# A change to a kernel

A Trainium2 kernel in raw Bass. Each change is traced through the code before it is run; then its result is given, and at the end why.

## The inputs

From the reference program:

~~~python
D_MODEL = 1024
BATCH = 1
SEQ = 128
DEPTH = 1
DEC_BATCH = 1
DEC_SEQ = 512
PAST_LEN = 128
GRID_W = 64
GLA_HEADS = 4
GLA_DK = D_MODEL // 16
GLA_DV = D_MODEL // 8
GLA_WIDTH = GLA_HEADS * GLA_DV
GATE_RANK = 16
GATE_NORM = 16.0
CHUNK = 64
POOL_WINDOWS = (2, 4, 8, 16)
POOL_GROUPS = 4
POOL_WIDTH = D_MODEL // 2
POOL_GC = POOL_WIDTH // POOL_GROUPS
MIX_WIDTH = GLA_WIDTH + POOL_WIDTH
N_EXPERTS = 16
CAPACITY_FACTOR = 2
D_FF_EXPERT = ((8 * D_MODEL // 3 + 127) // 128) * 128
SPLITS = (GLA_HEADS * GLA_DK, GLA_HEADS * GLA_DK, GLA_WIDTH, GLA_WIDTH, GATE_RANK, GATE_RANK, POOL_WIDTH)
IN_COLS = sum(SPLITS)
EPS = 1e-6
kernel_name = "hybrid_gla_pool_ecmoe_diffusion_step"
_drawn_inputs = setup_inputs
def setup_inputs(seed: int = 0) -> dict:
    key = jax.random.key(seed)
    ks = jax.random.split(key, 24)
    f32 = jnp.float32
    D = D_MODEL
    nrm = lambda k, shape, s: jax.random.normal(k, shape, f32) * s
    st_shape = (DEC_BATCH, DEPTH, GLA_HEADS, GLA_DK, GLA_DV)
    return {
        "x_prompt": nrm(ks[0], (BATCH, SEQ, D), 1.0),
        "x_sample": nrm(ks[1], (DEC_BATCH, DEC_SEQ, D), 1.0),
        "state_gla_fwd": nrm(ks[2], st_shape, 1.0),
        "state_gla_bwd": nrm(ks[3], st_shape, 1.0),
        "c": nrm(ks[4], (DEC_BATCH, D), 1.0),
        "c_ctx": nrm(ks[5], (D,), 1.0),
        "norm_mix_g": 1.0 + nrm(ks[6], (DEPTH, D), 0.02),
        "w_ada": nrm(ks[7], (DEPTH, D, 6 * D), 0.5 * D ** -0.5),
        "b_ada": nrm(ks[8], (DEPTH, 6 * D), 0.02),
        "w_in": nrm(ks[9], (DEPTH, D, IN_COLS), D ** -0.5),
        "w_a_up_f": nrm(ks[10], (DEPTH, GATE_RANK, GLA_HEADS * GLA_DK), GATE_RANK ** -0.5),
        "b_a_f": nrm(ks[11], (DEPTH, GLA_HEADS * GLA_DK), 0.1),
        "w_a_up_b": nrm(ks[12], (DEPTH, GATE_RANK, GLA_HEADS * GLA_DK), GATE_RANK ** -0.5),
        "b_a_b": nrm(ks[13], (DEPTH, GLA_HEADS * GLA_DK), 0.1),
        "gla_norm_g": 1.0 + nrm(ks[14], (DEPTH, GLA_DV), 0.02),
        "w_pool": nrm(ks[15], (DEPTH, POOL_GROUPS, POOL_GC, POOL_GC), POOL_GC ** -0.5),
        "pool_scale": 1.0 + nrm(ks[16], (DEPTH, POOL_WIDTH), 0.1),
        "w_out": nrm(ks[17], (DEPTH, MIX_WIDTH, D), MIX_WIDTH ** -0.5),
        "norm_ffn_g": 1.0 + nrm(ks[18], (DEPTH, D), 0.02),
        "w_router": nrm(ks[19], (DEPTH, D, N_EXPERTS), D ** -0.5),
        "w_e_gate": nrm(ks[20], (DEPTH, N_EXPERTS, D, D_FF_EXPERT), D ** -0.5),
        "w_e_up": nrm(ks[21], (DEPTH, N_EXPERTS, D, D_FF_EXPERT), D ** -0.5),
        "w_e_down": nrm(ks[22], (DEPTH, N_EXPERTS, D_FF_EXPERT, D), D_FF_EXPERT ** -0.5),
        "final_norm_g": 1.0 + nrm(ks[23], (D,), 0.02),
    }
def setup_inputs(seed=0):
    import zlib
    import numpy as np
    out = dict(_drawn_inputs(seed))
    spreads = {}
    factors = {'state_gla_fwd': 8.0,
     'state_gla_bwd': 8.0,
     'gla_norm_g': 8.0,
     'norm_ffn_g': 8.0,
     'final_norm_g': 2.905}
    for name, (base, spread) in spreads.items():
        noise = np.random.default_rng([zlib.crc32(name.encode()), seed]).standard_normal(out[name].shape)
        drawn = base * np.exp(spread * noise) if base else spread * noise
        out[name] = __import__('jax').numpy.asarray(drawn.astype(out[name].dtype))
    for name, factor in factors.items():
        out[name] = (out[name] * factor).astype(out[name].dtype)
    return out
~~~

## The kernel

This version passes the check below. Parts that the changes do not touch are left out, as marked.

~~~python
from contextlib import ExitStack
import concourse.bass as bass
from concourse import mybir
F32 = mybir.dt.float32
F32R = mybir.dt.float32r
U32 = mybir.dt.uint32
ALU = mybir.AluOpType
ACT = mybir.ActivationFunctionType
AX_X = mybir.AxisListType.X
P = 128
D = 1024
KD = D // P
L_LAT, L_CTX = 512, 128
T_LAT = L_LAT // P
TILES = T_LAT + 1
NTOK = L_LAT + L_CTX
LAT, CTX = 0, 1
HEADS, DK, DV, CHUNK = 4, 64, 128, 64
# ... lines 19 to 22 left out
EXPERTS = 16
FF = 2816
CAP_LAT, CAP_CTX = 2 * L_LAT // EXPERTS, 2 * L_CTX // EXPERTS
SLOTS = CAP_LAT + CAP_CTX
EPS = 1e-6
UNIT = 2048
RING = 11
PRE_RING = 3
SPLIT = 3
# ... lines 32 to 39 left out
PRE = [("ada", b, kh) for b in range(ADA_FIRST) for kh in range(2)]
WIN_BLOCKS = (0, 512, 1568, 1024)
# ... lines 42 to 60 left out
K_ID, K_TRIF, K_TRIB, K_POOL, K_COLS = 0, 128, 256, 384, 384 + 8 * 128
# ... lines 62 to 76 left out
    before = [q for q in range(j - 1, j - 5, -1) if q >= 0 and split_slot(q) == split_slot(j)]
# ... lines 78 to 84 left out
def build(nc, x_prompt, x_sample, state_fwd, state_bwd, c, c_ctx, norm_mix_g, w_ada, b_ada, w_in,
# ... lines 86 to 89 left out
    with ctx:
        base = (nc.sbuf_base + 63) // 64 * 64
        KB = 1024
# ... lines 93 to 95 left out
        SPL = RAW + RING * UNIT * 4
        DR = SPL + 2 * SPLIT * UNIT * 4
        EX = DR + 40 * KB
        def at(name, shape, dt, offset):
            return nc.alloc_sbuf_tensor_at(name, shape, dt, offset=offset)
# ... lines 101 to 117 left out
        modT = keep("modT", [P, 48, 2])
        modP = keep("modP", [P, 4, 2])
        scaleA = keep("scaleA", [P, KD, 2])
        scaleF = keep("scaleF", [P, KD, 2])
        eps = keep("eps", [P, 1])
        ss = keep("ss", [P, 20])
        rstd = keep("rstd", [P, 20])
# ... lines 125 to 141 left out
        S = at("S", [P, 24, HP, DV], F32, ST)
# ... lines 143 to 152 left out
        attn = at("attn", [P, TILES, HEADS, P], F32, HT + 10 * KB)
        eb = at("eb", [P, 2, 4, P], F32, HT + 20 * KB)
        enb = at("enb", [P, 2, 4, P], F32, HT + 24 * KB)
        kint = at("kint", [P, 2, 4, P], F32, HT + 28 * KB)
        kstT = at("kstT", [P, 2, 4, P], F32, HT + 32 * KB)
        kst = at("kst", [P, 2, 4, P], F32, HT + 36 * KB)
        on = at("on", [P, TILES, HEADS, P], F32, HT + 20 * KB)
        pT = at("pT", [P, 4, NTOK], F32, HT + 30 * KB)
        ojunk = at("ojunk", [P, P], F32, DR)
        wtmp = at("wtmp", [P, 512], F32, EX + K_POOL * 4)
        junk2 = at("junk2", [P, D], F32, EX + K_COLS * 4)
        xn2 = at("xn2", [P, TILES, D], F32, HT)
        xT = at("xT", [P, KD, P], F32, HT + 20 * KB)
        w_hix = at("w_hix", [P, UNIT], F32R, HT + 24 * KB)
        w_lox = at("w_lox", [P, UNIT], F32R, HT + 32 * KB)
        wrtS = at("wrtS", [P, 2, KD, EXPERTS], F32, wza_at)
# ... lines 169 to 182 stand in the diff
        prT = at("prT", [EXPERTS, NTOK], F32, ST + 20 * KB)
        pr = at("pr", [P, TILES, EXPERTS], F32, tk)
        prm = at("prm", [P, TILES], F32, tk + 320)
        prs = at("prs", [P, TILES], F32, tk + 352)
        gv = at("gv", [EXPERTS, SLOTS], F32, tk + 384)
        gi = at("gi", [EXPERTS, SLOTS], U32, tk + 704)
        gif = at("gif", [EXPERTS, SLOTS], F32, tk + 1024)
        gateT = at("gateT", [SLOTS, EXPERTS], F32, tk + 1344)
        idxT = at("idxT", [SLOTS, EXPERTS], U32, tk + 1408)
# ... lines 192 to 194 left out
        brow = at("brow", [2, EXPERTS], F32, tk + 1568)
        acc_sb = at("acc_sb", [P, TILES, D], F32, HT)
        fin_g = at("fin_g", [P, D], F32, HT + 20 * KB)
        fjunk = at("fjunk", [P, D], F32, HT + 24 * KB)
        ident = const[:, K_ID:K_ID + P]
# ... lines 200 to 203 left out
        bank = [ctx.enter_context(nc.psum_tensor(f"bank{n}", [P, 512], F32)) for n in range(8)]
# ... lines 205 to 220 left out
        xs_dram = nc.dram_tensor("xs_dram", (NTOK, D), F32).ap()
        xn2_dram = nc.dram_tensor("xn2_dram", (NTOK, D), F32).ap()
        acc_dram = nc.dram_tensor("acc_dram", (NTOK, D), F32).ap()
        def sem(name):
            return ctx.enter_context(nc.semaphore(name))
        vec_in, const_in = map(sem, ("vec_in", "const_in"))
        x_in = [sem(f"x_in{t}") for t in range(TILES)]
        small_in, up_in, state_in, xs_out, x_back, fin_in = map(sem, ("small_in", "up_in", "state_in", "xs_out", "x_back", "fin_in"))
        raw_full = [sem(f"raw_full{n}") for n in range(RING)]
        acc_out, xn2_out, xg_in, scattered, fin_n, out_done = map(sem, (
            "acc_out", "xn2_out", "xg_in", "scattered", "fin_n", "out_done"))
        acc_back = [sem(f"acc_back{t}") for t in range(TILES)]
# ... lines 233 to 238 stand in the diff
        mod_row, mod_ps, mod_done, gate_ps, gate_sb, gatef_sb = map(sem, ("mod_row", "mod_ps", "mod_done", "gate_ps", "gate_sb", "gatef_sb"))
        xT_ps, hl_done, hc_done, h_hi, h_lo = map(sem, ("xT_ps", "hl_done", "hc_done", "h_hi", "h_lo"))
        wza_h, wza_l, za_ps, za_sb = map(sem, ("wza_h", "wza_l", "za_ps", "za_sb"))
        la_ps, la_abs, la_exp, la_min, la_ln, la_done = map(sem, ("la_ps", "la_abs", "la_exp", "la_min", "la_ln", "la_done"))
        win_ps, evac_act, evac_dve = map(sem, ("win_ps", "evac_act", "evac_dve"))
        g_s1, g_exp, g_kst, g_attn, g_kstT, g_mask, g_kcopy, g_kv, g_kvs = map(sem, (
            "g_s1", "g_exp", "g_kst", "g_attn", "g_kstT", "g_mask", "g_kcopy", "g_kv", "g_kvs"))
        scan_done, o_ps, o_sq, o_rt, o_n = map(sem, ("scan_done", "o_ps", "o_sq", "o_rt", "o_n"))
        p_ps, p_sb, m_ps, m_hi, m_lo = map(sem, ("p_ps", "p_sb", "m_ps", "m_hi", "m_lo"))
        wo_ps, wo_ev, x2_sq, x2_rt, x2_n = map(sem, ("wo_ps", "wo_ev", "x2_sq", "x2_rt", "x2_n"))
# ... lines 249 to 255 stand in the diff
            "silu_done", "hid_done", "hidT_ps", "hidT_h", "hidT_l", "y_done", "gate_set"))
        y_free = sem("y_free")
        f_sq, f_rt, f_done = map(sem, ("f_sq", "f_rt", "f_done"))
        def rows(ap):
            return ap.rearrange("(k p) n -> p k n", p=P)
        def pre_source(n):
            kind, b, kh = PRE[n]
            if kind == "ada":
                w, c0 = w_ada[0], b * 512
            elif kind == "win":
                w, c0 = w_in[0], WIN_BLOCKS[b]
            else:
                w, c0 = w_out[0], b * 512
            return rows(w[kh * 512:(kh + 1) * 512, c0:c0 + 512])
        def expert_source(e, first, kind, g, h):
# ... lines 271 to 293 left out
        def tile_rows(dram, s):
            lo, hi = (0, L_LAT) if s == LAT else (L_LAT, NTOK)
# ... lines 296 to 298 left out
        def _(sp):
            def load(dst, src, done):
                sp.dma_start(dst, src).then_inc(done, 16)
# ... lines 302 to 306 left out
            for n in range(NPRE):
# ... lines 308 to 312 left out
                if n == WOUT0:
                    sp.wait_ge(g_s1, TILES)
                    sp.dma_start(gate_f[:, :], b_ada[0:1, 5 * D:6 * D].broadcast_to([SLOTS, D])).then_inc(gate_bias, 16)
                if n == FRONT - 1:
                    load(wza[:, :, :], rows(w_in[0, :, 1536:1568]), small_in)
                    load(wpool[:, :, :], w_pool[0].rearrange("g c d -> c g d"), small_in)
                    load(wrt[:, :, :], rows(w_router[0]), small_in)
            def expert_load(u, j, e, first):
                kind, g, h = u
                parts, _ = unit_shape(kind, g)
                load(raw[:, raw_slot(j), :].rearrange("p (k n) -> p k n", k=parts),
                     expert_source(e, first, kind, g, h), raw_full[raw_slot(j)])
            def fill(j):
                n = j + LEAD
                if EXP_SLOTS[n % RING] < PRE_RING and n < RING:
                    sp.wait_ge(lo_done, pre_last(EXP_SLOTS[n]) + 1)
                elif n == PRE_RING:
                    sp.wait_ge(wo_ps, 2 * T_LAT)
# ... lines 331 to 337 stand in the diff
                    sp.wait_ge(acc_out, 16 * TILES)
                elif n == 6:
                    sp.wait_ge(xg_in, 16)
# ... lines 341 to 348 left out
            with sp.Fori(0, EXPERTS - 2) as i:
# ... lines 350 to 352 left out
            for j in range(len(LAST)):
                sp.wait_ge(lo_done, unit(j - RING, EXPERTS - 1) + 1)
                expert_load(LAST[j], j, EXPERTS - 1, 0)
            sp.wait_ge(lo_done, unit(len(LAST), EXPERTS - 1))
            sp.dma_start(fin_g[:, :], final_norm_g.unsqueeze(0).broadcast_to([P, D])).then_inc(fin_in, 16)
            sp.wait_ge(scattered, 16 * EXPERTS)
# ... lines 359 to 366 left out
        def _(pool):
# ... lines 368 to 372 left out
            nc.gpsimd.memset(eps[:, :], EPS).then_inc(cleared, 1)
# ... lines 374 to 387 left out
            pool.dma_start(tile_rows(xs_dram, LAT), x_all[:, 0:T_LAT, :]).then_inc(xs_out, 16)
# ... lines 389 to 404 left out
            pool.dma_start(x2[:, 0:T_LAT, :], tile_rows(xs_dram, LAT)).then_inc(x_back, 16)
            pool.dma_start(x2[:, T_LAT, :], x_prompt[0]).then_inc(x_back, 16)
            for t in range(TILES):
                tok = slice(t * P, (t + 1) * P)
                pool.wait_ge(wo_ev, 2 * t + 2)
                pool.dma_start(acc_dram[tok, :], x2[:, t, :]).then_inc(acc_out, 16)
# ... lines 411 to 420 stand in the diff
                    pool.wait_ge(xe_ps, 2 * i + 2)
                    pool.wait_ge(xg_in, 16 * i + 16)
                    nc.gpsimd.tensor_copy(idx_g[:, :], idxT[:, bass.ds(i + 1, 1)]).then_inc(pool_step, 1)
# ... lines 424 to 432 left out
                nc.gpsimd.indirect_dma_start(
                    out=acc_dram[:, :], out_offset=bass.IndirectOffsetOnAxis(ap=idx_s[:, 0:1], axis=0),
                    in_=yrow[:, :], in_offset=None,
                    compute_op=ALU.add).then_inc(scattered, 16)
# ... lines 437 to 444 left out
        def _(act):
# ... lines 446 to 455 left out
            def high(u):
# ... lines 457 to 459 left out
                hi = w_hi[:, u % SPLIT, :] if pre_split(u) < SPLIT else w_hix[:, :]
                nc.scalar.copy(hi, raw[:, pre_slot(u), :]).then_inc(hi_done, 1)
# ... lines 462 to 464 left out
            nc.scalar.copy(vecT[:, :], bank[7][:, 0:V_ROWS]).then_inc(vecT_sb, 1)
# ... lines 466 to 468 left out
            nc.scalar.copy(cond[:, :, 0:2], silu_c[:, :].rearrange("p (s k) -> p k s", s=2)).then_inc(cond_hi, 1)
            def square(t):
# ... lines 471 to 473 left out
                nc.scalar.activation(rstd[:, t:t + 1], ss[:, t:t + 1], ACT.Sqrt, bias=eps[:, :], scale=1.0 / D).then_inc(x_rt, 1)
            def turned(t):
# ... lines 476 to 478 left out
                nc.scalar.copy(hT[:, 0:4, t * P:(t + 1) * P], bank[2 * (t % 2)][:, :].rearrange("p (k n) -> p k n", k=4)).then_inc(xT_act, 1)
            def mod_rows(b):
# ... lines 481 to 483 left out
                nc.scalar.copy(modrow[:, b % 2, :], ada_bank(b)[0:4, :]).then_inc(mod_row, 1)
# ... lines 485 to 507 left out
            nc.scalar.copy(wza_hi[:, :, 0:2 * RANK], wza[:, :, :]).then_inc(wza_h, 1)
            mod_rows(3)
            for k in range(KD):
                act.wait_ge(hl_done, k + 1)
                act.wait_ge(hc_done, k + 1)
                nc.scalar.copy(hT_hi[:, k, :], hT[:, k, :]).then_inc(h_hi, 1)
# ... lines 514 to 545 left out
            for t in range(TILES):
# ... lines 547 to 551 left out
                nc.scalar.copy(kst[:, t % 2], bank[6][:, :].rearrange("p (c t) -> p c t", c=4)).then_inc(g_kcopy, 1)
# ... lines 553 to 557 left out
                for ch in range(2):
                    act.wait_ge(g_kv, 2 * t + ch + 1)
                    kv = bank[7 - ch][:, :].rearrange("p (a h v) -> p a h v", a=2, h=HP)
                    for direction in range(2):
                        slot = state_slot(t, ch, direction, False)
                        nc.scalar.copy(S[:, slot], kv[:, direction]).then_inc(g_kvs, 1)
                high(ADA0 + 4 + 2 * t)
            for t in range(TILES):
                act.wait_ge(p_ps, t + 1)
                nc.scalar.copy(pT[:, :, t * P:(t + 1) * P], bank[5 + t % 2][:, :].rearrange("p (g t) -> p g t", g=4)).then_inc(p_sb, 1)
# ... lines 568 to 576 left out
            nc.scalar.activation(rstd[:, :], ss[:, :], ACT.Sqrt, bias=eps[:, :], scale=1.0 / DV).then_inc(o_rt, 1)
            for q in range(4):
                act.wait_ge(gate_ps, q + 1)
                nc.scalar.copy(gate_a[:, q // 2, q % 2 * 512:q % 2 * 512 + 512], bank[5 + q % 2][:, :]).then_inc(gate_sb, 1)
# ... lines 581 to 591 left out
            def square_row(t):
# ... lines 593 to 595 left out
                nc.scalar.activation(rstd[:, t:t + 1], ss[:, t:t + 1], ACT.Sqrt, bias=eps[:, :], scale=1.0 / D).then_inc(x2_rt, 1)
            def turned_row(t, q):
# ... lines 598 to 600 left out
                nc.scalar.copy(xT[:, 4 * q:4 * q + 4, :], bank[4 + q][:, :].rearrange("p (k n) -> p k n", k=4)).then_inc(xt_act, 1)
# ... lines 602 to 605 left out
            for t in range(1, T_LAT):
                turned_row(t - 1, 0)
                square_row(t)
            for t in range(T_LAT - 1):
# ... lines 610 to 615 stand in the diff
            turned_row(T_LAT, 0)
            turned_row(T_LAT, 1)
            exps(T_LAT)
            for h in range(2):
                act.wait_ge(grow_ps, h + 1)
                nc.scalar.copy(gate_row[:, h, :], bank[2 + h][0:2, :]).then_inc(grow_sb, 1)
            def high_of(j, i):
                act.wait_ge(raw_full[raw_slot(j)], raw_need(j, i))
                act.wait_ge(unit_used, unit(slot_free(j), i) + 1)
                nc.scalar.copy(hi_slot(j), raw[:, raw_slot(j), :]).then_inc(hi_done, 1)
            def high_first(j):
                act.wait_ge(raw_full[raw_slot(j)], raw_need(j, 0))
                if j < -1:
                    act.wait_ge(unit_used, [u for u in range(NPRE) if pre_split(u) == split_slot(j)][-1] + 1)
                else:
                    act.wait_ge(grow_ps, 2)
# ... lines 632 to 638 stand in the diff
                nc.scalar.activation(sg[:, g % 2, 0:w], bank[g % 2][0:SLOTS, 0:w], ACT.Silu).then_inc(silu_done, 1)
# ... lines 640 to 646 stand in the diff
                        hidden_high(j // 6, i)
                    if j in (7, 13, 19, 25):
                        silu(j // 6, j - 4, i)
                    if j == 27:
                        hidden_high(4, i)
                    if j == 28:
                        if not last:
                            act.wait_ge(unit_used, unit(25, i) + 1)
                            rows_high(i + 1)
# ... lines 656 to 658 left out
                    if j == 34:
                        silu(0, 31, i)
                    high_of(j, i)
                if last:
# ... lines 663 to 669 stand in the diff
            high_of(2, 0)
            with act.Fori(0, EXPERTS - 1) as i:
                expert(i, False)
            expert(EXPERTS - 1, True)
            act.wait_ge(fin_in, 16)
            for t in range(TILES):
# ... lines 676 to 678 left out
                nc.scalar.activation(rstd[:, t:t + 1], ss[:, t:t + 1], ACT.Sqrt, bias=eps[:, :], scale=1.0 / D).then_inc(f_rt, 1)
        @block.vector
        def _(dve):
# ... lines 682 to 691 left out
            def low(u):
                dve.wait_ge(hi_done, u + 1)
                hi, lo = (w_hi[:, u % SPLIT, :], w_lo[:, u % SPLIT, :]) if pre_split(u) < SPLIT else (w_hix[:, :], w_lox[:, :])
                nc.vector.tensor_tensor(lo, raw[:, pre_slot(u), :], hi, ALU.subtract).then_inc(lo_done, 1)
            def place(t):
                dve.wait_ge(x_in[t], 32)
                nc.vector.tensor_tensor(x_all[:, t, :], x_all[:, t, :], pos_sb[:, t, :], ALU.add).then_inc(x_pos, 1)
            def norm(t):
                dve.wait_ge(x_rt, t + 1)
                step(nc.vector.reciprocal(rstd[:, t:t + 1], rstd[:, t:t + 1]))
                nc.vector.tensor_scalar(xn[:, t, :], x_all[:, t, :], rstd[:, t:t + 1], None, ALU.mult).then_inc(x_norm, 1)
# ... lines 703 to 706 left out
            def mod_columns(b):
# ... lines 708 to 713 left out
                nc.vector.tensor_tensor(modT[:, 4 * b:4 * b + 4, :], modP[:, :, :], q[:, :, 2:4], ALU.add).then_inc(mod_done, 1)
            dve.wait_ge(cond_hi, 1)
            nc.vector.tensor_tensor(cond[:, :, 2:4], silu_c[:, :].rearrange("p (s k) -> p k s", s=2), cond[:, :, 0:2], ALU.subtract).then_inc(cond_lo, 1)
# ... lines 717 to 745 left out
            nc.vector.scalar_tensor_tensor(out=scaleA[:, :, :], in0=modT[:, 8:16, :], scalar=1.0, in1=gm, op0=ALU.add, op1=ALU.mult).then_inc(mod_done, 1)
# ... lines 747 to 749 left out
            def modulated(k):
                for s, lo, hi, done in ((LAT, 0, L_LAT, hl_done), (CTX, L_LAT, NTOK, hc_done)):
                    nc.vector.tensor_scalar(hT[:, k, lo:hi], hT[:, k, lo:hi], scaleA[:, k, s:s + 1],
                                            modT[:, k, s:s + 1], ALU.mult, ALU.add).then_inc(done, 1)
            modulated(0)
            dve.wait_ge(wza_h, 1)
            nc.vector.tensor_tensor(wza_lo[:, :, 0:2 * RANK], wza[:, :, :], wza_hi[:, :, 0:2 * RANK], ALU.subtract).then_inc(wza_l, 1)
            for k in range(KD):
# ... lines 758 to 760 left out
                nc.vector.tensor_tensor(hT_lo[:, k, :], hT[:, k, :], hT_hi[:, k, :], ALU.subtract).then_inc(h_lo, 1)
                if k in (3, 6):
                    low(8 + k // 3)
            for b in range(4):
# ... lines 765 to 776 left out
                if b == 1:
                    for t in range(TILES):
                        dve.wait_ge(la_ln, t + 1)
                        dve.wait_ge(la_min, t + 1)
                        nc.vector.tensor_tensor(la[:, t, :], la[:, t, :], lt[:, t, :], ALU.subtract).then_inc(la_done, 1)
# ... lines 782 to 866 left out
            for t in range(TILES):
# ... lines 868 to 871 left out
                nc.vector.tensor_tensor(on[:, t], on[:, t], proj[:, t, 3, :].rearrange("p (h v) -> p h v", h=HEADS), ALU.mult).then_inc(o_n, 1)
            for m in range(2 * HEADS):
# ... lines 874 to 876 left out
                nc.vector.scalar_tensor_tensor(out=mix[:, 0:T_LAT, 1, m, :], in0=mix_bank(m).rearrange("p (t n) -> p t n", t=T_LAT),
                                               scalar=scale, in1=mix[:, 0:T_LAT, 0, m, :], op0=ALU.mult, op1=ALU.subtract).then_inc(m_lo, 1)
                if h == HEADS - 1:
                    dve.wait_ge(m_hi, m + 1 + HEADS + (4 if m >= HEADS else 0))
                    for q in range(HEADS):
                        col = vecT[:, V_GGLA:V_GGLA + 1] if m < HEADS else vecT[:, V_PSC + q:V_PSC + q + 1]
                        nc.vector.scalar_tensor_tensor(out=mix[:, T_LAT, 1, m - 3 + q, :], in0=mix_ctx(m - 3 + q),
                                                       scalar=col, in1=mix[:, T_LAT, 0, m - 3 + q, :], op0=ALU.mult, op1=ALU.subtract).then_inc(m_lo, 1)
            dve.wait_ge(mod_done, ADA_SPLIT + 1)
            gf = vecT[:, V_GFFN:V_GFFN + KD].unsqueeze(2).broadcast_to([P, KD, 2])
            nc.vector.scalar_tensor_tensor(out=scaleF[:, :, :], in0=modT[:, 32:40, :], scalar=1.0, in1=gf, op0=ALU.add, op1=ALU.mult).then_inc(mod_done, 1)
            dve.wait_ge(mod_done, ADA_SPLIT + 2)
            for st in (LAT, CTX):
                nc.vector.tensor_tensor(wrtS[:, st], wrt[:, :, :], scaleF[:, :, st].unsqueeze(2).broadcast_to([P, KD, EXPERTS]), ALU.mult).then_inc(wrt_set, 1)
            low(WOUT0 + 3)
            dve.wait_ge(brow_ps, 1)
            nc.vector.tensor_copy(brow[:, :], bank[6][0:2, 0:EXPERTS]).then_inc(brow_set, 1)
            dve.wait_ge(gate_sb, 4)
            dve.wait_ge(x_back, 32)
            def residual(t, half):
                cols = slice(half * 512, half * 512 + 512)
                if t < T_LAT:
                    dve.wait_ge(wo_ps, 2 * t + half + 1)
                else:
                    dve.wait_ge(unit_used, WOUT0 + 2 * half + 2)
                step(nc.vector.tensor_tensor(wtmp[:, :], bank[2 * (t % 2) + half][:, :], gate_a[:, CTX if t == T_LAT else LAT, cols], ALU.mult))
                nc.vector.tensor_tensor(x2[:, t, cols], x2[:, t, cols], wtmp[:, :], ALU.add).then_inc(wo_ev, 1)
                dve.wait_ge(wo_ev, 2 * t + half + 1)
            def norm2(t):
                dve.wait_ge(x2_rt, t + 1)
                step(nc.vector.reciprocal(rstd[:, t:t + 1], rstd[:, t:t + 1]))
                nc.vector.tensor_scalar(xn2[:, t, :], x2[:, t, :], rstd[:, t:t + 1], None, ALU.mult).then_inc(x2_n, 1)
# ... lines 909 to 913 left out
            def less_max(t):
# ... lines 915 to 917 left out
                nc.vector.tensor_scalar(pr[:, t, :], lg, prm[:, t:t + 1], None, ALU.subtract).then_inc(r_sub, 1)
            def share(t):
                dve.wait_ge(r_exp, t + 1)
                step(nc.vector.reciprocal(prs[:, t:t + 1], prs[:, t:t + 1]))
                nc.vector.tensor_scalar(pr[:, t, :], pr[:, t, :], prs[:, t:t + 1], None, ALU.mult).then_inc(r_pr, 1)
# ... lines 923 to 941 left out
            less_max(T_LAT - 1)
            share(T_LAT - 1)
            dve.wait_ge(r_prT, 1)
# ... lines 945 to 953 stand in the diff
                    less_max(T_LAT)
                if r == 6:
                    share(T_LAT)
            dve.wait_ge(r_prT, 2)
            step(nc.vector.tensor_copy(prT[:, L_LAT:NTOK], bank[7][0:EXPERTS, P:2 * P]))
            for r in range(CAP_CTX // 8):
                best(L_LAT, CAP_LAT + 8 * r, r == CAP_CTX // 8 - 1)
            step(nc.vector.tensor_copy(gif[:, :], gi[:, :]))
# ... lines 962 to 967 stand in the diff
                dve.wait_ge(hi_done, unit(j, i) + 1)
                nc.vector.tensor_tensor(lo_slot(j), raw[:, raw_slot(j), :], hi_slot(j), ALU.subtract).then_inc(lo_done, 1)
            def modulate(i, q):
                dve.wait_ge(xe_ps, 2 * i + q + 1)
                ps = bank[5][:, 0:4 * SLOTS].rearrange("p (k s) -> p k s", k=4)
                for s, lo, hi in ((LAT, 0, CAP_LAT), (CTX, CAP_LAT, SLOTS)):
                    nc.vector.tensor_tensor(xem[:, 4 * q:4 * q + 4, lo:hi], ps[:, :, lo:hi],
                                            scaleF[:, 4 * q:4 * q + 4, s].unsqueeze(2).broadcast_to([P, 4, hi - lo]), ALU.mult).then_inc(xe_mul, 1)
                if q == 0:
                    return
                dve.wait_ge(xe_mul, 4 * i + 4)
                for s, lo, hi in ((LAT, 0, CAP_LAT), (CTX, CAP_LAT, SLOTS)):
                    nc.vector.tensor_tensor(xem[:, :, lo:hi], xem[:, :, lo:hi],
# ... lines 981 to 987 stand in the diff
                nc.vector.tensor_tensor(hid[:, g % 2, 0:w], sg[:, g % 2, 0:w], bank[6 + g % 2][0:SLOTS, 0:w], ALU.mult).then_inc(hid_done, 1)
# ... lines 989 to 996 stand in the diff
                dve.wait_ge(y_free, i + 1)
                for half in range(2):
                    cols = slice(half * 512, half * 512 + 512)
                    nc.vector.scalar_tensor_tensor(out=yrow[:, cols], in0=bank[2 + half][0:SLOTS, :], scalar=gate_cur[:, :],
                                                   in1=gate_f[:, cols], op0=ALU.mult, op1=ALU.mult).then_inc(y_done, 1)
                dve.wait_ge(y_done, 2 * i + 4)
            def expert(i, last):
                nc.vector.tensor_copy(gate_cur[:, :], gateT[:, bass.ds(i, 1)]).then_inc(gate_set, 1)
                for j in range(3, len(LAST) if last else EXP_UNITS + 3):
# ... lines 1006 to 1009 left out
                    if j in (18, 24) and not last:
                        modulate(i + 1, j // 24)
                    if j == 27:
                        hidden_low(4, i)
                    if j == 28:
                        if not last:
                            rows_low(i + 1)
# ... lines 1017 to 1023 left out
                    low_of(j, i)
                if last:
                    hidden_low(5, i)
                    weigh(i, True)
# ... lines 1028 to 1043 stand in the diff
            low_of(2, 0)
            with dve.Fori(0, EXPERTS - 1) as i:
                expert(i, False)
            expert(EXPERTS - 1, True)
            dve.wait_ge(fin_in, 16)
            for t in range(TILES):
                dve.wait_ge(f_rt, t + 1)
                step(nc.vector.reciprocal(rstd[:, t:t + 1], rstd[:, t:t + 1]))
                nc.vector.scalar_tensor_tensor(out=acc_sb[:, t, :], in0=acc_sb[:, t, :], scalar=rstd[:, t:t + 1], in1=fin_g[:, :],
                                               op0=ALU.mult, op1=ALU.mult).then_inc(f_done, 1)
        @block.tensor
        def _(pe):
            def product(out, xh, xl, wh, wl, first, last):
                nc.tensor.matmul(out, xh, wh, start=first, stop=False)
                nc.tensor.matmul(out, xh, wl, start=False, stop=False)
# ... lines 1059 to 1069 left out
            nc.tensor.transpose(bank[7][:, 0:V_ROWS], vecs[:, :], ident[0:V_ROWS, 0:V_ROWS]).then_inc(vecT_ps, 1)
            pe.wait_ge(cond_hi, 1)
            pe.wait_ge(cond_lo, 1)
            def ada(b):
# ... lines 1074 to 1079 left out
                for kh in range(2):
                    split_ready(u0 + kh)
                    wh, wl = parts(u0 + kh, 4)
# ... lines 1083 to 1133 left out
            for kh in range(2):
                split_ready(WIN0 + kh)
                wh, wl = parts(WIN0 + kh, 4)
# ... lines 1137 to 1148 left out
            for b in range(1, 4):
                for kh in range(2):
                    u = WIN0 + 2 * b + kh
                    split_ready(u)
                    wh, wl = parts(u, 4)
# ... lines 1154 to 1231 left out
            for t in range(TILES):
                for h in range(HEADS):
                    hp, r = h // 2, slice(h % 2 * DK, h % 2 * DK + DK)
                    cols = slice(h * DV, (h + 1) * DV)
# ... lines 1236 to 1274 left out
            def mixed(t, half, kh, ks):
                u = WOUT0 + 2 * half + kh
                if t == 0:
                    split_ready(u)
                if t >= 2 and kh == 0 and ks[0] == 0:
                    pe.wait_ge(wo_ev, 2 * (t - 2) + half + 1)
                wh, wl = parts(u, 4)
                for k in ks:
                    kk = 4 * kh + k
                    last = product(bank[2 * (t % 2) + half][:, :], mix[:, t, 0, kk, :], mix[:, t, 1, kk, :], wh[:, k, :], wl[:, k, :], kk == 0, kk == KD - 1)
                if ks[-1] == 3:
                    if t == TILES - 1:
                        last.then_inc(unit_used, 1)
                    elif kh == 1:
                        last.then_inc(wo_ps, 1)
            def turn_row(t):
                pe.wait_ge(x2_n, t + 1)
                for q in range(2):
                    if t >= 1:
                        if q == 0:
                            pe.wait_ge(xt_act, t)
                        else:
                            pe.wait_ge(xt_dve, t)
                    for k in range(4):
                        last = nc.tensor.transpose(bank[4 + q][:, k * P:(k + 1) * P], xn2[:, t, (4 * q + k) * P:(4 * q + k + 1) * P], ident)
                    last.then_inc(xt_ps, 1)
            def logits(t):
                st = CTX if t == T_LAT else LAT
                if t == 0:
                    pe.wait_ge(wrt_set, 2)
                    pe.wait_ge(brow_set, 1)
                if t < T_LAT:
                    pe.wait_ge(xt_act, t + 1)
                    pe.wait_ge(xt_dve, t + 1)
                else:
                    pe.wait_ge(xt_act, t + 2)
                out = bank[7][:, t * EXPERTS:(t + 1) * EXPERTS]
# ... lines 1312 to 1327 stand in the diff
                mixed(t, 0, 0, every)
                mixed(t, 0, 1, every)
                if t >= 1:
                    turn_row(t - 1)
                mixed(t, 1, 0, every)
                mixed(t, 1, 1, every)
# ... lines 1334 to 1365 stand in the diff
                else:
                    pe.wait_ge(xe_mul, 4 * i + 2)
                for k in range(4):
                    last = nc.tensor.transpose(bank[5][:, k * SLOTS:(k + 1) * SLOTS], xg[:, (4 * q + k) * P:(4 * q + k + 1) * P],
                                               ident[0:SLOTS, 0:SLOTS])
                last.then_inc(xe_ps, 1)
            def slot_parts(j, k):
                return [w.rearrange("p (k n) -> p k n", k=k) for w in (hi_slot(j), lo_slot(j))]
# ... lines 1374 to 1380 stand in the diff
                    kk = n_k * h + k
                    nc.tensor.matmul(out, xe_hi[:, kk, :], wh[:, k, :], start=kk == 0, stop=False)
                    nc.tensor.matmul(out, xe_lo[:, kk, :], wh[:, k, :], start=False, stop=False)
                pe.wait_ge(lo_done, unit(j, i) + 1)
                for k in range(n_k):
                    last = nc.tensor.matmul(out, xe_hi[:, n_k * h + k, :], wl[:, k, :], start=False, stop=h == n_u - 1 and k == n_k - 1)
                last.then_inc(unit_used, 1)
            def turn_hidden(g, i):
                pe.wait_ge(hid_done, i * GROUPS + g + 1)
                for q in range(unit_shape("up", g)[1] // P):
                    last = nc.tensor.transpose(bank[4][:, q * SLOTS:(q + 1) * SLOTS], hid[:, g % 2, q * P:(q + 1) * P],
                                               ident[0:SLOTS, 0:SLOTS])
                last.then_inc(hidT_ps, 1)
            def down(g, h, j, i):
                wh, wl = slot_parts(j, 2)
                if h == 0:
                    pe.wait_ge(hidT_l, i * GROUPS + g + 1)
                if g == 0 and h == 0:
                    pe.wait_ge(y_done, 2 * i + 2)
                pe.wait_ge(hi_done, unit(j, i) + 1)
# ... lines 1401 to 1413 stand in the diff
                for j, (kind, g, h) in enumerate(LAST if last else BODY):
                    if kind == "down":
                        if last and g == GROUPS - 1:
# ... lines 1417 to 1419 left out
                    if kind == "next_gate" and h == 0:
                        pe.wait_ge(xe_l, i + 2)
                    into(kind.removeprefix("next_"), g, h, j, i)
# ... lines 1423 to 1426 left out
                    if j == 29:
                        turn_hidden(5, i)
                    if j in (14, 20) and not last:
# ... lines 1430 to 1437 stand in the diff
            expert(EXPERTS - 1, True)
_INS = ["x_prompt", "x_sample", "state_gla_fwd", "state_gla_bwd", "c", "c_ctx", "norm_mix_g", "w_ada", "b_ada", "w_in",
        "w_a_up_f", "b_a_f", "w_a_up_b", "b_a_b", "gla_norm_g", "w_pool", "pool_scale", "w_out", "norm_ffn_g",
        "w_router", "w_e_gate", "w_e_up", "w_e_down", "final_norm_g"]
_OUTS = [(1, L_CTX, D), (1, L_LAT, D), (1, 1, HEADS, DK, DV), (1, 1, HEADS, DK, DV)]
def shape_constants():
# ... lines 1444 to 1450 left out
    for g, w in enumerate(POOLS):
        for s, seg in ((LAT, GRID_W), (CTX, L_CTX)):
            start = i // seg * seg
            lo = np.maximum(i - w // 2, start)
            hi = np.minimum(i - w // 2 + w - 1, start + seg - 1)
# ... lines 1456 to 1480 left out
~~~

## The check

Each version is built for the chip and then run in the instruction-level simulator with its race detector on. The run must end, and the outputs must be finite and agree with the reference within bounds. A version can fail by a data race, a semaphore race, a deadlock, NaN or inf, wrong values, a read of memory that it has not written, or a refusal by the build. The simulator fills memory that was never written with NaN and refuses most reads of bytes that still belong to an earlier tile.

## Change 1, to the kernel above

~~~diff
--- before.py
+++ after.py
@@ -169,14 +169,14 @@
         ada_raw = at("ada_raw", [P, 4, UNIT], F32, DR)
         gate_row = at("gate_row", [2, 2, 512], F32, modrow_at)
         xg = at("xg", [SLOTS, D], F32, EX + K_COLS * 4)
-        xem = at("xem", [P, KD, SLOTS], F32, DR + 32 * KB)
-        xe_hi = at("xe_hi", [P, KD, SLOTS], F32R, DR + 32 * KB + 2560)
-        xe_lo = at("xe_lo", [P, KD, SLOTS], F32R, DR + 32 * KB + 5120)
+        xem = at("xem", [P, KD, SLOTS], F32, DR + 28 * KB)
+        xe_hi = at("xe_hi", [P, KD, P], F32R, DR + 32 * KB)
+        xe_lo = at("xe_lo", [P, KD, P], F32R, DR + 36 * KB)
         sg = at("sg", [SLOTS, 2, GROUP], F32, DR)
         hid = at("hid", [SLOTS, 2, GROUP], F32, DR + 4 * KB)
-        hT2_hi = at("hT2_hi", [P, 2, 4, SLOTS], F32R, DR + 8 * KB)
-        hT2_lo = at("hT2_lo", [P, 2, 4, SLOTS], F32R, DR + 8 * KB + 2560)
-        yrow = at("yrow", [SLOTS, D], F32, DR + 14 * KB)
+        hT2_hi = at("hT2_hi", [P, 2, 4, P], F32R, DR + 8 * KB)
+        hT2_lo = at("hT2_lo", [P, 2, 4, P], F32R, DR + 12 * KB)
+        yrow = at("yrow", [SLOTS, D], F32, DR + 16 * KB)
         w_hi3 = at("w_hi3", [P, UNIT], F32R, DR + 20 * KB)
         w_lo3 = at("w_lo3", [P, UNIT], F32R, late)
         tk = EX + K_COLS * 4 + 4 * KB
@@ -233,6 +233,7 @@
         hi_done, lo_done, unit_used = map(sem, ("hi_done", "lo_done", "unit_used"))
         act_step, dve_step, pool_step = map(sem, ("act_step", "dve_step", "pool_step"))
         cleared, pool_turn = sem("cleared"), sem("pool_turn")
+        padded = sem("padded")
         vecT_ps, vecT_sb, cond_hi, cond_lo = map(sem, ("vecT_ps", "vecT_sb", "cond_hi", "cond_lo"))
         x_pos, x_sq, x_rt, x_norm = map(sem, ("x_pos", "x_sq", "x_rt", "x_norm"))
         xT_act, xT_dve = map(sem, ("xT_act", "xT_dve"))
@@ -249,7 +250,9 @@
         xt_ps, xt_act, xt_dve, lg_ps, wrt_set, brow_ps, brow_set = map(sem, (
             "xt_ps", "xt_act", "xt_dve", "lg_ps", "wrt_set", "brow_ps", "brow_set"))
         r_sub, r_exp, r_pr, r_prT = map(sem, ("r_sub", "r_exp", "r_pr", "r_prT"))
-        ada_in, gate_bias, grow_ps, grow_sb, x2_rc = map(sem, ("ada_in", "gate_bias", "grow_ps", "grow_sb", "x2_rc"))
+        ada_in = [sem(f"ada_in{q}") for q in range(4)]
+        gate_bias, grow_ps, grow_sb, x2_rc = map(sem, ("gate_bias", "grow_ps", "grow_sb", "x2_rc"))
+        x0_mod, x0_h, x0_l, primed = map(sem, ("x0_mod", "x0_h", "x0_l", "primed"))
         topk, idx_ps, idx_sb = map(sem, ("topk", "idx_ps", "idx_sb"))
         xe_ps, xe_mul, xe_mod, xe_h, xe_l = map(sem, ("xe_ps", "xe_mul", "xe_mod", "xe_h", "xe_l"))
         silu_done, hid_done, hidT_ps, hidT_h, hidT_l, y_done, gate_set = map(sem, (
@@ -331,7 +334,7 @@
                     for q in range(4):
                         b, kh = divmod(q, 2)
                         c0 = (ADA_SPLIT + b) * 512
-                        load(ada_raw[:, q, :].rearrange("p (k n) -> p k n", k=4), rows(w_ada[0, kh * 512:(kh + 1) * 512, c0:c0 + 512]), ada_in)
+                        load(ada_raw[:, q, :].rearrange("p (k n) -> p k n", k=4), rows(w_ada[0, kh * 512:(kh + 1) * 512, c0:c0 + 512]), ada_in[q])
                     sp.wait_ge(unit_used, NPRE)
                 elif n == 5:
                     sp.wait_ge(x2_n, TILES)
@@ -411,10 +414,16 @@
                 pool.wait_ge(x2_n, t + 1)
                 pool.dma_start(xn2_dram[tok, :], xn2[:, t, :]).then_inc(xn2_out, 16)
             pool.wait_ge(xn2_out, 16 * TILES)
-            pool.wait_ge(idx_sb, 2)
+            pool.wait_ge(idx_sb, 1)
             nc.gpsimd.indirect_dma_start(
                 out=xg[:, :], out_offset=None, in_=xn2_dram[:, :],
                 in_offset=bass.IndirectOffsetOnAxis(ap=idxT[:, 0:1], axis=0)).then_inc(xg_in, 16)
+            pool.wait_ge(grow_ps, 2)
+            for t in (xe_hi, xe_lo):
+                nc.gpsimd.memset(t[:, :, SLOTS:P].bitcast(F32), 0.0).then_inc(padded, 1)
+            for t in (hT2_hi, hT2_lo):
+                for g in range(2):
+                    nc.gpsimd.memset(t[:, g, :, SLOTS:P].bitcast(F32), 0.0).then_inc(padded, 1)
             steps0 = n[0]
             def rows_of(i, last):
                 if not last:
@@ -610,6 +619,7 @@
                 exps(t)
             turned_row(T_LAT - 1, 0)
             exps(T_LAT - 1)
+            nc.scalar.activation(rstd[:, TILES:TILES + 1], eps[:, :], ACT.Sqrt).then_inc(primed, 1)
             square_row(T_LAT)
             act.wait_ge(x2_rc, 1)
             nc.scalar.activation(xn2[:, T_LAT, :], x2[:, T_LAT, :], ACT.Copy, scale=rstd[:, T_LAT:TILES]).then_inc(x2_n, 1)
@@ -632,7 +642,7 @@
                 nc.scalar.copy(hi_slot(j), raw[:, raw_slot(j), :]).then_inc(hi_done, 1)
             def rows_high(i):
                 act.wait_ge(xe_mod, 2 * i + 2)
-                nc.scalar.copy(xe_hi[:, :, :], xem[:, :, :]).then_inc(xe_h, 1)
+                nc.scalar.copy(xe_hi[:, :, 0:SLOTS], xem[:, :, :]).then_inc(xe_h, 1)
             def silu(g, done, i):
                 w = unit_shape("up", g)[1]
                 act.wait_ge(unit_used, unit(done, i) + 1)
@@ -640,7 +650,7 @@
             def hidden_high(g, i):
                 n_k = unit_shape("up", g)[1] // P
                 act.wait_ge(hidT_ps, i * GROUPS + g + 1)
-                nc.scalar.copy(hT2_hi[:, g % 2, 0:n_k], bank[4][:, 0:n_k * SLOTS].rearrange("p (c s) -> p c s", c=n_k)).then_inc(hidT_h, 1)
+                nc.scalar.copy(hT2_hi[:, g % 2, 0:n_k, 0:SLOTS], bank[4][:, 0:n_k * SLOTS].rearrange("p (c s) -> p c s", c=n_k)).then_inc(hidT_h, 1)
             def expert(i, last):
                 for j in range(3, len(LAST) if last else EXP_UNITS + 3):
                     if j in (5, 11, 17, 23):
@@ -663,7 +673,10 @@
                     hidden_high(5, i)
             for j in range(-LEAD, 0):
                 high_first(j)
-            rows_high(0)
+            act.wait_ge(x0_mod, 2)
+            nc.scalar.copy(xe_hi[:, 0:4, 0:SLOTS], xem[:, 0:4, :]).then_inc(x0_h, 1)
+            act.wait_ge(xe_mod, 2)
+            nc.scalar.copy(xe_hi[:, 4:8, 0:SLOTS], xem[:, 4:8, :]).then_inc(xe_h, 1)
             high_of(0, 0)
             high_of(1, 0)
             silu(0, -1, 0)
@@ -945,9 +958,9 @@
             step(nc.vector.tensor_copy(prT[:, 0:L_LAT], bank[6][0:EXPERTS, :]))
             for r in range(CAP_LAT // 8):
                 best(0, 8 * r, r == CAP_LAT // 8 - 1)
-                if r == 0:
+                if r == 1:
                     residual(T_LAT, 1)
-                if r == 1:
+                if r == 2:
                     dve.wait_ge(x2_rt, TILES)
                     nc.vector.reciprocal(rstd[:, T_LAT:TILES], rstd[:, T_LAT:TILES]).then_inc(x2_rc, 1)
                 if r == 5:
@@ -962,6 +975,7 @@
             nc.vector.tensor_scalar(gif[:, CAP_LAT:SLOTS], gif[:, CAP_LAT:SLOTS], float(L_LAT), None, ALU.add).then_inc(topk, 1)
             dve.wait_ge(idx_ps, 1)
             nc.vector.tensor_copy(idxT[:, :], bank[1][0:SLOTS, EXPERTS:2 * EXPERTS]).then_inc(idx_sb, 1)
+            dve.wait_ge(idx_ps, 2)
             nc.vector.tensor_copy(gateT[:, :], bank[1][0:SLOTS, 0:EXPERTS]).then_inc(idx_sb, 1)
             dve.wait_ge(idx_sb, 2)
             def low_of(j, i):
@@ -981,7 +995,7 @@
                                             modT[:, 24:32, s].unsqueeze(2).broadcast_to([P, KD, hi - lo]), ALU.add).then_inc(xe_mod, 1)
             def rows_low(i):
                 dve.wait_ge(xe_h, i + 1)
-                nc.vector.tensor_tensor(xe_lo[:, :, :], xem[:, :, :], xe_hi[:, :, :], ALU.subtract).then_inc(xe_l, 1)
+                nc.vector.tensor_tensor(xe_lo[:, :, 0:SLOTS], xem[:, :, :], xe_hi[:, :, 0:SLOTS], ALU.subtract).then_inc(xe_l, 1)
             def hidden(g, i):
                 w = unit_shape("up", g)[1]
                 dve.wait_ge(silu_done, i * GROUPS + g + 1)
@@ -989,8 +1003,8 @@
             def hidden_low(g, i):
                 n_k = unit_shape("up", g)[1] // P
                 dve.wait_ge(hidT_h, i * GROUPS + g + 1)
-                nc.vector.tensor_tensor(hT2_lo[:, g % 2, 0:n_k], bank[4][:, 0:n_k * SLOTS].rearrange("p (c s) -> p c s", c=n_k),
-                                        hT2_hi[:, g % 2, 0:n_k], ALU.subtract).then_inc(hidT_l, 1)
+                nc.vector.tensor_tensor(hT2_lo[:, g % 2, 0:n_k, 0:SLOTS], bank[4][:, 0:n_k * SLOTS].rearrange("p (c s) -> p c s", c=n_k),
+                                        hT2_hi[:, g % 2, 0:n_k, 0:SLOTS], ALU.subtract).then_inc(hidT_l, 1)
             def weigh(i, last):
                 dve.wait_ge(unit_used, unit((len(LAST) if last else EXP_UNITS) - 1, i) + 1)
                 dve.wait_ge(gate_set, i + 1)
@@ -1028,16 +1042,29 @@
             dve.sem_inc(y_done, 2)
             for j in range(-LEAD, -1):
                 low_of(j, 0)
+            for q in range(2):
+                part_mod = x0_mod if q == 0 else xe_mod
+                dve.wait_ge(xe_ps, q + 1)
+                ps = bank[5][:, 0:4 * SLOTS].rearrange("p (k s) -> p k s", k=4)
+                ks = slice(4 * q, 4 * q + 4)
+                for s, lo, hi in ((LAT, 0, CAP_LAT), (CTX, CAP_LAT, SLOTS)):
+                    nc.vector.tensor_tensor(xem[:, ks, lo:hi], ps[:, :, lo:hi],
+                                            scaleF[:, ks, s].unsqueeze(2).broadcast_to([P, 4, hi - lo]), ALU.mult).then_inc(xe_mul, 1)
+                dve.wait_ge(xe_mul, 2 * q + 2)
+                for s, lo, hi in ((LAT, 0, CAP_LAT), (CTX, CAP_LAT, SLOTS)):
+                    nc.vector.tensor_tensor(xem[:, ks, lo:hi], xem[:, ks, lo:hi],
+                                            modT[:, 24 + 4 * q:28 + 4 * q, s].unsqueeze(2).broadcast_to([P, 4, hi - lo]), ALU.add).then_inc(part_mod, 1)
+            dve.wait_ge(x0_h, 1)
+            nc.vector.tensor_tensor(xe_lo[:, 0:4, 0:SLOTS], xem[:, 0:4, :], xe_hi[:, 0:4, 0:SLOTS], ALU.subtract).then_inc(x0_l, 1)
+            dve.wait_ge(xe_h, 1)
+            nc.vector.tensor_tensor(xe_lo[:, 4:8, 0:SLOTS], xem[:, 4:8, :], xe_hi[:, 4:8, 0:SLOTS], ALU.subtract).then_inc(xe_l, 1)
+            low_of(-1, 0)
             dve.wait_ge(gate_bias, 16)
             for half in range(2):
                 cols = slice(half * 512, half * 512 + 512)
                 dve.wait_ge(gate_ps, 5 + half)
                 nc.vector.tensor_tensor(gate_f[:, cols], gate_f[:, cols], bank[2 + half][0:SLOTS, :], ALU.add).then_inc(gatef_sb, 1)
             dve.wait_ge(gatef_sb, 2)
-            modulate(0, 0)
-            modulate(0, 1)
-            rows_low(0)
-            low_of(-1, 0)
             low_of(0, 0)
             low_of(1, 0)
             hidden(0, 0)
@@ -1312,16 +1339,16 @@
                 for k in range(KD):
                     nc.tensor.matmul(out, xT[:, k, :], wrtS[:, st, k, :], start=k == 0, stop=False)
                 nc.tensor.matmul(out, ident[0:2, st:st + 1].broadcast_to([2, P]), brow[:, :], start=False, stop=True).then_inc(lg_ps, 1)
-            def gate_rows(b, kh):
+            def gate_rows(b, kh, ks):
                 out = bank[2 + b][0:2, :]
-                pe.wait_ge(ada_in, 64)
-                if kh == 0:
+                pe.wait_ge(ada_in[2 * b + kh], 16)
+                if kh == 0 and ks[0] == 0:
                     pe.wait_ge(wo_ev, 2 * (T_LAT - 1) + b + 1)
                 w = ada_raw[:, 2 * b + kh, :].rearrange("p (k n) -> p k n", k=4)
                 x = silu_c[:, :].rearrange("p (s k) -> p k s", s=2)
-                for k in range(4):
+                for k in ks:
                     last = nc.tensor.matmul(out, x[:, 4 * kh + k, :], w[:, k, :], start=kh + k == 0, stop=kh + k == 4)
-                if kh == 1:
+                if kh == 1 and ks[-1] == 3:
                     last.then_inc(grow_ps, 1)
             every = range(4)
             for t in range(T_LAT):
@@ -1334,32 +1361,34 @@
                 if t >= 1:
                     logits(t - 1)
             mixed(T_LAT, 0, 0, every)
+            turn_row(T_LAT - 1)
             mixed(T_LAT, 0, 1, range(2))
-            turn_row(T_LAT - 1)
+            logits(T_LAT - 1)
             mixed(T_LAT, 0, 1, range(2, 4))
-            logits(T_LAT - 1)
-            mixed(T_LAT, 1, 0, every)
             pe.wait_ge(r_pr, T_LAT)
             for t in range(T_LAT):
                 last = nc.tensor.transpose(bank[6][0:EXPERTS, t * P:(t + 1) * P], pr[:, t, :], ident)
             last.then_inc(r_prT, 1)
+            mixed(T_LAT, 1, 0, every)
             mixed(T_LAT, 1, 1, every)
-            gate_rows(0, 0)
-            gate_rows(0, 1)
+            gate_rows(0, 0, every)
+            gate_rows(0, 1, range(2))
             turn_row(T_LAT)
-            gate_rows(1, 0)
+            gate_rows(0, 1, range(2, 4))
             logits(T_LAT)
-            gate_rows(1, 1)
+            gate_rows(1, 0, range(2))
             pe.wait_ge(r_pr, TILES)
             nc.tensor.transpose(bank[7][0:EXPERTS, P:2 * P], pr[:, T_LAT, :], ident).then_inc(r_prT, 1)
+            gate_rows(1, 0, range(2, 4))
+            gate_rows(1, 1, every)
+            pe.wait_ge(topk, 1)
+            nc.tensor.transpose(bank[1][0:SLOTS, EXPERTS:2 * EXPERTS], gif[:, :], ident[0:EXPERTS, 0:EXPERTS]).then_inc(idx_ps, 1)
+            nc.tensor.transpose(bank[1][0:SLOTS, 0:EXPERTS], gv[:, :], ident[0:EXPERTS, 0:EXPERTS]).then_inc(idx_ps, 1)
             for half in range(2):
                 pe.wait_ge(grow_sb, half + 1)
                 for st, lo, hi in ((LAT, 0, CAP_LAT), (CTX, CAP_LAT, SLOTS)):
                     last = nc.tensor.matmul(bank[2 + half][lo:hi, :], ident[0:2, st:st + 1].broadcast_to([2, hi - lo]), gate_row[:, half, :], start=True, stop=True)
                 last.then_inc(gate_ps, 1)
-            pe.wait_ge(topk, 1)
-            nc.tensor.transpose(bank[1][0:SLOTS, 0:EXPERTS], gv[:, :], ident[0:EXPERTS, 0:EXPERTS])
-            nc.tensor.transpose(bank[1][0:SLOTS, EXPERTS:2 * EXPERTS], gif[:, :], ident[0:EXPERTS, 0:EXPERTS]).then_inc(idx_ps, 1)
             def turn_rows(i, q):
                 if q == 0:
                     pe.wait_ge(xg_in, 16 * i + 16)
@@ -1374,7 +1403,7 @@
             def into(kind, g, h, j, i):
                 n_k, w = unit_shape(kind, g)
                 wh, wl = slot_parts(j, n_k)
-                out = bank[(0 if kind == "gate" else 6) + g % 2][0:SLOTS, 0:w]
+                out = bank[(0 if kind == "gate" else 6) + g % 2][:, 0:w]
                 n_u = KD // n_k
                 pe.wait_ge(hi_done, unit(j, i) + 1)
                 for k in range(n_k):
@@ -1401,13 +1430,13 @@
                 halves_ = [slice(half * 512, half * 512 + 512) for half in range(2)]
                 for q in range(2):
                     for half, cols in enumerate(halves_):
-                        out = bank[2 + half][0:SLOTS, :]
+                        out = bank[2 + half][:, :]
                         nc.tensor.matmul(out, hT2_hi[:, g % 2, 2 * h + q, :], wh[:, q, cols], start=g == 0 and h == 0 and q == 0, stop=False)
                         nc.tensor.matmul(out, hT2_lo[:, g % 2, 2 * h + q, :], wh[:, q, cols], start=False, stop=False)
                 pe.wait_ge(lo_done, unit(j, i) + 1)
                 for q in range(2):
                     for half, cols in enumerate(halves_):
-                        last = nc.tensor.matmul(bank[2 + half][0:SLOTS, :], hT2_hi[:, g % 2, 2 * h + q, :], wl[:, q, cols],
+                        last = nc.tensor.matmul(bank[2 + half][:, :], hT2_hi[:, g % 2, 2 * h + q, :], wl[:, q, cols],
                                                 start=False, stop=g == GROUPS - 1 and q == 1)
                 last.then_inc(unit_used, 1)
             def expert(i, last):
@@ -1430,8 +1459,11 @@
                         turn_rows(i + 1, j // 20)
             turn_rows(0, 0)
             turn_rows(0, 1)
-            pe.wait_ge(xe_l, 1)
+            pe.wait_ge(x0_l, 1)
+            pe.wait_ge(padded, 6)
             for j, (kind, g, h) in enumerate(FIRST):
+                if h == 1:
+                    pe.wait_ge(xe_l, 1)
                 into(kind.removeprefix("next_"), g, h, j - LEAD, 0)
             with pe.Fori(0, EXPERTS - 1) as i:
                 expert(i, False)
~~~

### Trace

1. Hunks in order.
   - Layout: `xem` moves to DR+28K. `xe_hi`/`xe_lo` and `hT2_hi`/`hT2_lo` widen from SLOTS (80) to P columns, and `yrow` moves to DR+16K.
   - Semaphores: `padded`, `ada_in[0..3]`, `x0_mod`, `x0_h`, `x0_l` and `primed` are new.
   - SP: each ada load gets its own semaphore.
   - Pool: the gather waits `idx_sb` 1, and six memsets follow.
   - ACT: a Sqrt into `rstd` column 5; sliced writes; the first expert's rows are rounded in halves.
   - DVE: the `r` slots shift by one; `idx_ps` is waited twice; the first modulation is written out and moved ahead of `gate_f`.
   - PE: `gate_rows` gains `ks`; order changes around the context tile; the idx transposes go first and each increments; outputs span 128 partitions; `x0_l` and `padded` are waited.

2. Layout in bytes.
   - `hT2_hi` is 2·4·128·4 = 4096, at DR+8K..12K. `hT2_lo` fills 12K..16K and `yrow` 16K..20K.
   - `w_hi3` is 8 KiB, 20K..28K. `xem` is 8·80·4 = 2560, from 28K. `xe_hi` is 32K..36K and `xe_lo` 36K..40K, ending at EX.
   - No two of these meet. `ada_raw`, however, is 32 KiB at DR, so `xem` now lies in `ada_raw[:, 3]`, which spans 24K..32K.

3. Can DVE write `xem` while PE still reads `ada_raw[:, 3]`? `gate_rows(1, 1, every)` is its last reader. DVE writes after `dve.wait_ge(xe_ps, q + 1)`, and `turn_rows(0, 0)` stands later on PE. The Trainium skill on TensorE states that matmuls complete in program order, so `xe_ps` 1 implies the read is over. The hT2 memsets (8K..16K) wait `grow_ps` 2, which the last `gate_rows` matmul raises.

4. Padding: who writes columns 80..127? Two memsets for xe plus 2·2 for hT2 make 6, matching `pe.wait_ge(padded, 6)` before the first `into`. ACT and DVE write 0:SLOTS, disjoint bytes. GpSimd touches SBUF only. Extra output rows 80..127 are sums of zeros, and readers take 0:SLOTS. The Trainium skill does not say whether a bitcast memset satisfies the builder for F32R; the omitted lines hide whether the `wza_hi` padding does likewise.

5. `gate_rows` with `ks`: start holds only at kh+k = 0, stop only at 1+3 = 4. The `grow_ps` increment needs kh 1 and `ks[-1]` 3, so the calls give one for each b. Each of the four waits matches one 16 on `ada_in[2b+kh]`. Bank 2+b waits `wo_ev` 7 and 8 as its first reuse requires.

6. First expert counts.
   - q=0: `xe_mul` reaches 2, DVE waits 2, the two adds raise `x0_mod` to 2. PE's second `turn_rows` waits `xe_mul` 4·0+2 = 2, so bank 5 is free.
   - q=1: `xe_mul` 4, `xe_mod` 2. ACT raises `x0_h` 1, then `xe_h` 1; DVE raises `x0_l` 1, then `xe_l` 1.
   - Expert 1 waits `xe_mod` 4 and `xe_h` 2, so totals agree with the loop.
   - h=0 reads kk 0..3 under `x0_l`; h=1 waits `xe_l`.

7. Does the new DVE order block? `low_of(-1, 0)` needs ACT's `high_first(-1)`, which waits `grow_ps` 2 and precedes the `x0_mod` wait on ACT. No cycle there. The `gate_f` adds now follow, yet PE's first `down` waits `hidT_l`, which DVE raises after `gatef_sb`. Banks 2 and 3 are therefore read before being overwritten.

8. PE order for the context tile: `logits(T_LAT - 1)` now precedes `mixed(T_LAT, 0, 1, range(2, 4))`. It needs `xt_dve` 4. If DVE ran `residual(T_LAT, 0)` before its turned copy of tile 3, that residual would wait `unit_used` WOUT0+2 from the later `mixed`, a cycle. DVE lines 923 to 941 are left out, so this stays unknown. The wait on `r_pr` 4 needs `share(3)`, which precedes `residual(T_LAT, 1)` at r = 1; that needs `mixed(T_LAT, 1, 1)`, later on PE, and is not blocking.

9. Context softmax: `x2_rc` at r = 2 comes after `residual(T_LAT, 1)` at r = 1, so ACT's `square_row(T_LAT)` can run. Then follow `turn_row(T_LAT)`, `logits(T_LAT)`, `less_max` at r = 5, `share` at 6 and `r_prT` 2. `topk` needs none of the gate broadcasts now placed behind it. The primed Sqrt writes `rstd` column 5; the later printed norm loops use columns 0..4.

10. The idx hunk. PE issues back to back: `transpose(bank[1][0:SLOTS, EXPERTS:2 * EXPERTS], gif...)` with `idx_ps` 1, then `transpose(bank[1][0:SLOTS, 0:EXPERTS], gv...)` with `idx_ps` 2. DVE does `wait_ge(idx_ps, 1)` and reads `bank[1][0:SLOTS, EXPERTS:2 * EXPERTS]`. What orders the second transpose with that read? PE has no wait between its two transposes, and DVE waits for 2 only before the `gateT` copy. Nothing does.

11. Are the bytes disjoint? Yes: columns 16..31 against 0..15, so the values do not alias. Yet both accesses cover partitions 0..79 of bank 1, quadrants 0 to 2. The Trainium skill on PSUM says a TensorE write and a VectorE read of one bank and quadrant collide even at disjoint columns, that the hardware does not arbitrate, and that semaphores must guard by bank × quadrant. The version before incremented `idx_ps` only on the second transpose, which kept DVE off the bank until both were done.

12. Do the other users of these results hold? The gather waits `idx_sb` 1, raised by the `idxT` copy, so its indices are written. `gateT` is copied after `idx_ps` 2, and DVE waits `idx_sb` 2. Bank 1's previous reader, `residual(T_LAT, 1)`, precedes `topk` on DVE. Only the first copy against the second transpose is exposed.

13. Weighing: space, padding, split-half counts and the printed waits close. Step 8 rests on unseen lines. The unordered pair on bank 1 is the one fault the printed lines show. Whether it is reported depends on the detector applying the bank rule to disjoint columns, or on actual overlap in time; if it looks only at bytes, the version should run through with right values. The forecast is a PSUM bank conflict, with considerable doubt.

Verdict before the run: it fails with a data race (chance of passing: 46 in 100).

### Result

The version failed with a data race.

~~~text
PsumBankConflict: PSUM bank conflict (core 0): DVE READ(bank1) and the earlier PE WRITE(bank1) both use PSUM bank 1, partitions 0-31, and nothing orders them: the earlier instruction is PE instruction #1474 and engine DVE is only synchronized with PE instructions through #1473.
Prior Instruction I-4277 :  PE Matmult out=[dt.float32@bank1_set:[[512, 80], [1, 16]]] in=[dt.float32@const_52_set:[[1408, 16], [1, 16]], dt.float32@gv_122_set:[[80, 16], [1, 80]]] start_tensor_calc=True stop_tensor_calc=True is_transpose=True tile_size=(32, 128) tile_position=(0, 0)  update:S[idx_ps]++1
Current Instruction I-2203 : DVE TensorCopy wait:S[idx_ps]>=1 out=[dt.uint32@idxT_126_set:[[16, 80], [1, 16]]] in=[dt.float32@bank1_set+16:[[512, 80], [1, 16]]]  update:S[idx_sb]++1
~~~

## Trying a fix

Steps 10 and 11 found this: PE #1474, the `gv` transpose into bank 1, is unordered with the `idxT` read, synchronized only through #1473. DVE must wait for `idx_ps` 2 before its first copy. The gather keeps `idx_sb` 1, and PE gains no wait.

~~~diff
--- before.py
+++ after.py
@@ -974,7 +974,6 @@
             step(nc.vector.tensor_copy(gif[:, :], gi[:, :]))
             nc.vector.tensor_scalar(gif[:, CAP_LAT:SLOTS], gif[:, CAP_LAT:SLOTS], float(L_LAT), None, ALU.add).then_inc(topk, 1)
-            dve.wait_ge(idx_ps, 1)
+            dve.wait_ge(idx_ps, 2)
             nc.vector.tensor_copy(idxT[:, :], bank[1][0:SLOTS, EXPERTS:2 * EXPERTS]).then_inc(idx_sb, 1)
-            dve.wait_ge(idx_ps, 2)
             nc.vector.tensor_copy(gateT[:, :], bank[1][0:SLOTS, 0:EXPERTS]).then_inc(idx_sb, 1)
             dve.wait_ge(idx_sb, 2)
~~~

Both transposes increment `idx_ps`, so the value 2 is reached and puts both PE writes before both DVE reads of bank 1. PE needs nothing from DVE between the two transposes, so no cycle arises. No space or total changes. The remaining risk is a later fault that the stop hid, in the moved `xem` area, the padding or the first expert's halves; the counts of those printed lines close, so passing is likely. Chance of passing: 84 in 100.

The patched version passed the check.

The pass confirms that waiting for `idx_ps` 2 removes the reported conflict and uncovers no other fault; the patched version was not run on a chip. It cures the fault, because both PE writes now precede both DVE reads. Given up is the `idxT` copy starting before the `gv` transpose ends. Another place would be `pe.wait_ge(idx_sb, 1)` between the transposes. No run tests the other hunks alone.

## Why change 1 failed

By the Trainium skill's page on PSUM, TensorE and VectorE must be kept apart by bank and quadrant, not by address. In the passing kernel only the second transpose incremented `idx_ps`, so a wait for 1 covered both. By the same page, overlap in time on a chip raises `PSUM_COLLISION` and mostly corrupts the colliding read, here of gather indices; this was not run.

The trace in hindsight. Steps 10 and 11 decided it, and they hold. Step 5 miscounts in "the four waits": there are six `gate_rows` calls, so six waits on four semaphores, and each is met by its semaphore's one load. Step 13's doubt whether the detector "looks only at bytes" is settled by the message, which names the bank. Step 8 rested on left-out DVE lines; the patched version keeps that PE order and passes, so its possible cycle does not occur. Step 4's doubt about the F32R bitcast memsets is settled for the builder and simulator by the same pass. Step 12's limit, that only the first copy is exposed, agrees with the message.

To carry over. When a wait that covered two PE writes to one PSUM bank is split so that a VectorE or ScalarE read may start after the first, check that the second write lies in another bank or quadrant, or that a wait orders it against the read; disjoint columns do not suffice.
